# A change to a kernel

A Trainium2 kernel in raw Bass. Each change is traced through the code before it is run; then its result is given, and at the end why.

## The inputs

From the reference program:

~~~python
D_MODEL = 1024
BATCH = 1
SEQ = 1024
DEPTH = 2
D_MIX = D_MODEL
A_WIDTH = D_MIX // 2
A_GROUPS = 8
A_GDIM = A_WIDTH // A_GROUPS
CHUNK = 128
B_HEADS = 8
HEAD_DIM = (D_MIX - A_WIDTH) // B_HEADS
B_WIDTH = B_HEADS * HEAD_DIM
IDX_HEADS = 8
IDX_DIM = HEAD_DIM
TOPK_MAX = 256
Q_BLOCK = 128
ROPE_THETA = 10000.0
LN_EPS = 1e-5
ALPHA = (2.0 * DEPTH) ** 0.25
BETA = (8.0 * DEPTH) ** -0.25
SPLITS = (A_WIDTH, A_WIDTH, A_WIDTH, B_WIDTH, HEAD_DIM, HEAD_DIM, B_WIDTH,
          IDX_HEADS * IDX_DIM, IDX_DIM, IDX_HEADS)
D_IN = sum(SPLITS)
SPLIT_POINTS = tuple(int(p) for p in np.cumsum(SPLITS)[:-1])
DEPTH_2 = 1
GRID_W = 64
PLE_DIM = 256
ATT_HEADS = 8
ATT_KV_HEADS = 2
HEAD_DIM_2 = 128
DN_HEADS = 8
DN_DK = 128
DN_DV = 128
CONV_K = 5
CHUNK_2 = 64
EPS = 1e-6
ATT_W = ATT_HEADS * HEAD_DIM_2
KV_W = ATT_KV_HEADS * HEAD_DIM_2
DN_KW = DN_HEADS * DN_DK
DN_VW = DN_HEADS * DN_DV
_drawn_inputs = setup_inputs
def setup_inputs(seed=0):
    out = dict(first_inputs(seed))
    for name, value in second_inputs(seed + 1).items():
        if name != "x":
            out[name + "_2"] = value
    return out
def setup_inputs(seed=0):
    import zlib
    import numpy as np
    out = dict(_drawn_inputs(seed))
    spreads = {}
    factors = {'v_norm_g': 8.0,
     'v_norm_b': 8.0,
     'b_spatial': 8.0,
     'norm_pre_2': 2.885,
     'q_norm_2': 8.0,
     'k_norm_2': 8.0,
     'dn_norm_2': 21.26,
     'norm_post_2': 13.985,
     'ple_norm_2': 18.176}
    for name, (base, spread) in spreads.items():
        noise = np.random.default_rng([zlib.crc32(name.encode()), seed]).standard_normal(out[name].shape)
        drawn = base * np.exp(spread * noise) if base else spread * noise
        out[name] = __import__('jax').numpy.asarray(drawn.astype(out[name].dtype))
    for name, factor in factors.items():
        out[name] = (out[name] * factor).astype(out[name].dtype)
    return out
~~~

## The kernel

This version passes the check below. Parts that the changes do not touch are left out, as marked.

~~~python
from contextlib import ExitStack
import numpy as np
import concourse.bass as bass
from concourse import mybir
F32 = mybir.dt.float32
F32R = mybir.dt.float32r
I32 = mybir.dt.int32
U32 = mybir.dt.uint32
ALU = mybir.AluOpType
ACT = mybir.ActivationFunctionType
AX = mybir.AxisListType.X
P = 128
# ... lines 13 to 76 left out
class Core:
    def __init__(self, nc, t, keep):
        self.nc, self.t, self.keep, self.n = nc, t, keep, 0
        self.sems = []
        self.out_stored = [nc.alloc_semaphore(f"out_stored{i}") for i in range(3)]
# ... lines 82 to 163 left out
class FirstTile:
    def __init__(self, k, ctx, l):
# ... lines 166 to 174 left out
        (self.s_x, self.s_w, self.s_st, self.s_mv, self.s_pow, self.s_rstd, self.s_xn, self.s_xT, self.s_hf) = (
# ... lines 176 to 184 left out
    def stats(self, dve):
        dve.wait_ge(self.s_x, 16)
        for i in range(2):
            dve.bn_stats(self.st[:, i, :], self.x[:, i * HALF:(i + 1) * HALF]).then_inc(self.s_st, 1)
        dve.wait_ge(self.s_st, 2)
# ... lines 190 to 211 left out
class InputsAhead:
    def __init__(self, k, ctx):
# ... lines 214 to 221 left out
        (self.s_np, self.s_sx, self.s_pow, self.s_rx, self.s_xn, self.s_xT, self.s_hf, self.s_hi, self.s_lo, self.s_st,
# ... lines 223 to 279 left out
    def store_h(self, sp):
        sp.wait_ge(self.s_hf, 1)
        sp.dma_start(self.k.t["hTd"][:, :, 0:P], self.hf[:, :].rearrange("p (c q) -> p c q", q=P)).then_inc(self.s_st, 16)
# ... lines 283 to 293 left out
        whole = k.sb(ctx, "whole", [P, 2, NT, HD // 2], I32)
# ... lines 295 to 571 left out
def stage_select(k, l, h, block):
# ... lines 573 to 584 left out
    with ExitStack() as ctx:
        ring = h.qs[:, :, :].rearrange("p r (x n) -> p r x n", x=2)
        RING, STAGING, LEAD, TMP = HEADS, 3, 2, 4
# ... lines 588 to 609 left out
        s_st = [k.sem(f"stored{i}") for i in range(TMP)]
# ... lines 611 to 690 left out
        def _(act):
# ... lines 692 to 705 left out
            def store(u):
# ... lines 707 to 713 left out
                act.dma_start(dst, tmp[u % TMP][:, :]).then_inc(s_st[u % TMP], 16)
            def evacuate(units):
                for u in units:
                    c, m = divmod(u, NT)
                    act.wait_ge(s_mm, u + 1)
                    if u >= TMP:
                        act.wait_ge(s_st[u % TMP], 16 * (u // TMP))
# ... lines 721 to 814 left out
            for i in BLOCKS:
                keys = (i + 1) * P
                o = SC_OFF[i - FREE_BLOCKS]
                acc = h.score[:, o:o + keys]
                for hd in range(HEADS):
                    dve.wait_ge(s_relu, n + 1)
                    if hd:
                        dve.wait_ge(s_acc, n)
                        dve.scalar_tensor_tensor(acc, rbuf[n % 2][:, 0:keys], h.widx[:, i, hd:hd + 1], acc,
                                                 ALU.mult, ALU.add).then_inc(s_acc, 1)
                    else:
                        dve.tensor_scalar(acc, rbuf[n % 2][:, 0:keys], h.widx[:, i, hd:hd + 1], None,
                                          ALU.mult).then_inc(s_acc, 1)
                    n += 1
                dve.wait_ge(s_acc, n)
                link(dve.tensor_tensor(acc[:, i * P:keys], acc[:, i * P:keys], k.cst[:, C_CAUS:C_CAUS + P], ALU.add))
            spans = [h.score[:, SC_OFF[b]:SC_OFF[b + 1]] for b in range(NB)]
            sizes = [SC_OFF[b + 1] - SC_OFF[b] for b in range(NB)]
            def count(op, scalars, blocks):
                for b in blocks:
                    s1 = scalars if isinstance(scalars, float) else scalars[:, b:b + 1]
                    ins = dve.tensor_scalar(junk[:, SC_OFF[b]:SC_OFF[b + 1]], spans[b], s1, 0.0, op, ALU.add,
                                            accum_out=cnt[:, b:b + 1])
                link(ins)
            def finish(blocks):
                cols = slice(blocks[0], blocks[-1] + 1)
                thr = cur[:, :].bitcast(F32)
                link(dve.tensor_tensor(thr[:, cols], thr[:, cols], sgn[:, cols], ALU.mult))
                for b in blocks:
                    ins = dve.tensor_scalar(spans[b], spans[b], sgn[:, b:b + 1], None, ALU.mult)
                link(ins)
                count(ALU.is_gt, thr, blocks)
                link(dve.tensor_scalar(need[:, cols], cnt[:, cols], -1.0, float(TOP), ALU.mult, ALU.add))
                equal, rank = rbuf
                for b in blocks:
                    m = sizes[b]
                    link(dve.tensor_scalar(equal[:, 0:m], spans[b], thr[:, b:b + 1], None, ALU.is_equal))
                    link(dve.tensor_tensor_scan(rank[:, 0:m], equal[:, 0:m], equal[:, 0:m], 0.0, ALU.add, ALU.max))
                    link(dve.scalar_tensor_tensor(equal[:, 0:m], rank[:, 0:m], need[:, b:b + 1], equal[:, 0:m],
                                                  ALU.is_le, ALU.mult))
                    link(dve.scalar_tensor_tensor(equal[:, 0:m], spans[b], thr[:, b:b + 1], equal[:, 0:m],
                                                  ALU.is_gt, ALU.add))
                    link(dve.tensor_scalar(spans[b], equal[:, 0:m], -1.0, -NEG, ALU.add, ALU.mult))
            count(ALU.is_ge, 0.0, range(NB))
            link(dve.tensor_scalar(cnt[:, :], cnt[:, :], float(TOP), None, ALU.is_ge))
            for b in range(NB):
                other = float(sizes[b] - TOP + 1)
                ins = dve.tensor_scalar(need[:, b:b + 1], cnt[:, b:b + 1], float(TOP) - other, other, ALU.mult, ALU.add)
            link(dve.tensor_scalar(sgn[:, :], cnt[:, :], 2.0, -1.0, ALU.mult, ALU.add))
            for b in reversed(range(NB)):
                ins = dve.tensor_scalar(spans[b], spans[b], sgn[:, b:b + 1], None, ALU.mult)
            link(ins)
            both = h.score[:, SC_OFF[OWN]:SC_OFF[NB]]
            for b in range(2):
                dve.tensor_scalar(wneed[:, b:b + 1], need[:, OWN + b:OWN + b + 1], 2.0, -float(sizes[OWN + b]),
                                  ALU.mult, ALU.add)
            link(dve.tensor_scalar(low.bitcast(U32), both.bitcast(U32), 0xFFFF, None, ALU.bitwise_and))
            link(dve.tensor_tensor(key[:, :].bitcast(U32), both.bitcast(U32), low.bitcast(U32), ALU.bitwise_xor))
            dve.tensor_copy(low, low.bitcast(I32))
            dve.tensor_copy(key[:, :], key[:, :].bitcast(I32)).then_inc(s_key, 1)
            own = range(OWN)
            link(dve.memset(cur[:, :], 0))
            for bit in range(30, -1, -1):
                link(dve.tensor_scalar(cand[:, 0:OWN], cur[:, 0:OWN], 1 << bit, None, ALU.bitwise_or))
                count(ALU.is_ge, cand[:, :].bitcast(F32), own)
                link(dve.tensor_tensor(kept[:, 0:OWN], cnt[:, 0:OWN], need[:, 0:OWN], ALU.is_ge))
                link(dve.copy_predicated(cur[:, 0:OWN], kept[:, 0:OWN], cand[:, 0:OWN]))
            dve.wait_ge(s_rest, 1)
            finish(own)
            dve.wait_ge(s_found, 1)
            dve.tensor_scalar(cand[:, OWN:NB].bitcast(I32), whigh[:, :], -1.0, 32768.0, ALU.mult, ALU.add)
            link(dve.tensor_scalar(kept[:, OWN:NB].bitcast(I32), wlow[:, :], -1.0, 0.5, ALU.mult, ALU.add))
            link(dve.tensor_tensor(cur[:, OWN:NB], cand[:, OWN:NB], kept[:, OWN:NB], ALU.bitwise_or))
            finish(range(OWN, NB))
        done = Store()
        done.s_mm, done.early, done.all = s_mm, PRE_TILES, NT * len(CHUNKS)
        done.s_lo, done.slices = s_lo, PRE + SLICES
        done.s_ev, done.s_st, done.TMP = s_ev, s_st, TMP
    return done
def stage_attend(k, l, h, block, done, following):
# ... lines 895 to 901 stand in the diff
    ROWS = GH // 2 * P
    with ExitStack() as ctx:
        zb = [k.sb(ctx, f"zb{i}_{l}", [P, 4, P]) for i in range(2)]
        yb = [k.sb(ctx, f"yb{i}_{l}", [P, 4, P]) for i in range(2)]
        ya = [k.sb(ctx, f"ya{i}_{l}", [P, 4, P]) for i in range(VT)]
        free_bias = k.sb(ctx, f"free_bias_{l}", [P, FREE_BLOCKS * P])
        pm = [k.sb(ctx, f"pm{i}_{l}", [P, SEQ]) for i in range(PM)]
        pT = [k.sb(ctx, f"pT{i}_{l}", [P, NT, 2, GH // 2, P]) for i in range(2)]
        mx = k.sb(ctx, f"mx_{l}", [P, N])
        nm = k.sb(ctx, f"nm_{l}", [P, N])
        rs = k.sb(ctx, f"rs_{l}", [P, N])
        ri = k.sb(ctx, f"ri_{l}", [P, N])
        gq = [k.sb(ctx, f"gq{i}_{l}", [P, HALF]) for i in range(2)]
        sq = [k.sb(ctx, f"gsq{i}_{l}", [P, HEADS, 2, HD]) for i in range(2)]
        cosq = k.sb(ctx, f"gcos_{l}", [P, HEADS, 2, HD // 2])
        sinq = k.sb(ctx, f"gsin_{l}", [P, HEADS, 2, HD // 2])
        za = [k.sb(ctx, f"gza{i}_{l}", [P, HALF]) for i in range(2)]
        ws = k.sb(ctx, f"ws_{l}", [P, GROUPS, P])
        gv = k.sb(ctx, f"gv_{l}", [P, VT, HALF])
        wmT = k.sb(ctx, f"wmT_{l}", [P, GROUPS, P])
        bs = k.sb(ctx, f"bs_{l}", [P, GROUPS])
        vg = k.sb(ctx, f"vg_{l}", [P, 2, A_W])
        uz = k.sb(ctx, f"guz_{l}", [P, VT, HALF])
        st = k.sb(ctx, f"gst_{l}", [P, VT, 6])
        mv = k.sb(ctx, f"gmv_{l}", [P, 2, VT, 2])
        rstd = k.sb(ctx, f"grstd_{l}", [P, 2, VT])
        power = k.sb(ctx, f"gpow_{l}", [P, VT])
        s_qk, s_msk, s_nm, s_exp, s_ri, s_T, s_pT, s_pv, s_km, s_zs, s_y, s_ch = (k.sem(n) for n in (
            "scores", "masked", "neg_max", "exps", "inverse_sums", "turned", "turned_kept", "values", "mix_kept",
            "z_times_values", "y_b", "dve_chain"))
        s_in, s_hi, s_lo, s_mv, s_rstd, s_vc, s_vg, s_vn, s_uz, s_wm, s_mix, s_pow = (k.sem(n) for n in (
            "inputs", "q_hi", "q_lo", "mean_var", "rstd", "v_centred", "v_scaled", "v_normed", "u_times_z", "w_masked",
            "mixed", "power"))
        s_q = [k.sem(f"q_loaded{i}") for i in range(2)]
        s_zb = [k.sem(f"zb_loaded{i}") for i in range(2)]
        s_za = [k.sem(f"za_loaded{i}") for i in range(2)]
        s_v, s_u, s_ws = k.sem("v_loaded"), k.sem("u_loaded"), k.sem("w_spatial_loaded")
        s_bst = [k.sem(f"y_b_stored{i}") for i in range(2)]
        s_ast = [k.sem(f"y_a_stored{i}") for i in range(2)]
        def parts(p):
            return [range(a, min(a + 4, TILE[p] + 1)) for a in range(0, TILE[p] + 1, 4)]
        def q_after(n):
            return n // HEADS + 2 if n % HEADS == 6 and n // HEADS + 2 < NT else None
        def y_after(n):
            i, hd = divmod(n, HEADS)
            return VT * (i // 3 - 1) + hd - 2 if i in (4, 7) and 2 <= hd < 2 + VT else None
        def mix_after(n):
            i, hd = divmod(n, HEADS)
            return (i // 3 - 1, hd // 2) if i in (3, 6) and hd % 2 == 0 else None
        def values_after(n):
            return (n // GH - 1, n % GH - 1) if n >= GH and n % GH else None
        turn_at, extra_at = [6], []
        for n in range(N):
            extra_at.append(turn_at[n] + len(parts(n // HEADS)))
            turn_at.append(extra_at[n] + (2 if q_after(n) is not None else 0) + (1 if y_after(n) is not None else 0))
        def q_turn(m):
            return 4 * m if m < 2 else extra_at[HEADS * (m - 2) + 6]
        def y_turn(m):
            b, j = divmod(m, VT)
            return extra_at[HEADS * (4 + 3 * b) + 2 + j]
        @block.sync
        def _(sp):
            def load_q(m):
                if m >= 2:
                    sp.wait_ge(s_lo, m - 1)
                sp.dma_start(gq[m % 2][:, :], t["pj"][0, :, TILE[m], :]).then_inc(s_q[m % 2], 16)
            def load_zb(i):
                if i >= 2:
                    sp.wait_ge(s_y, 2 * (i - 1))
                cols = slice(TILE[i] * P, (TILE[i] + 1) * P)
                sp.dma_start(zb[i % 2][:, :, :], t["pj_zbT"][:, :, cols]).then_inc(s_zb[i % 2], 16)
            def load_za(m):
                if m >= 2:
                    sp.wait_ge(s_uz, m - 1)
                sp.dma_start(za[m % 2][:, :], t["pj"][2, :, m, :]).then_inc(s_za[m % 2], 16)
            def load_v(b):
                if b:
                    sp.wait_ge(s_mix, 4 * b)
                sp.dma_start(gv[:, :, :], t["pj"][1, :, VT * b:VT * (b + 1), :]).then_inc(s_v, 16)
            def load_u(b):
# ... lines 982 to 984 left out
            def store_b(i):
                sp.wait_ge(s_y, 2 * (i + 1))
                cols = slice(TILE[i] * P, (TILE[i] + 1) * P)
# ... lines 988 to 992 left out
            for i in range(done.TMP):
                sp.wait_ge(done.s_st[i], 16 * (NT // done.TMP))
# ... lines 995 to 1000 left out
            for i in range(done.TMP):
                sp.wait_ge(done.s_st[i], 16 * (done.all // done.TMP))
# ... lines 1003 to 1012 left out
            for i in range(NT):
# ... lines 1014 to 1033 left out
                if i == 6:
# ... lines 1035 to 1038 left out
                    for p in range(following.LEAD):
                        m = following.ORDER[p]
                        sp.wait_ge(s_ast[m % 2], 16 * (m // 2 + 1))
                        sp.wait_ge(s_bst[TILE.index(m) % 2], 16 * (TILE.index(m) // 2 + 1))
# ... lines 1043 to 1045 left out
        def _(pe):
            ident = k.cst[:, C_ID:C_ID + P]
            def scores(n):
                p, hd = divmod(n, HEADS)
                i = TILE[p]
# ... lines 1051 to 1099 left out
            def values(v, slot):
                i = TILE[v // 2]
# ... lines 1102 to 1134 left out
        def _(act):
            def exps(n):
                keys = (TILE[n // HEADS] + 1) * P
# ... lines 1138 to 1153 left out
            def keep_q(m):
                for q in range(2):
                    src = turned(q_turn(m) + q)
                    act.activation(h.qs[:, 4 * q:4 * q + 4, TILE[m] * P:(TILE[m] + 1) * P], src, ACT.Copy).then_inc(s_pT, 1)
# ... lines 1158 to 1208 left out
        def _(dve):
            link = chainer(dve, s_ch)
            def rope_products(m):
                dve.wait_ge(s_q[m % 2], 16 * (m // 2 + 1))
                src = gq[m % 2][:, :].rearrange("p (h a d) -> p h a d", h=HEADS, a=2)
                cos, sin = k.rope[:, 0, TILE[m]], k.rope[:, 1, TILE[m]]
# ... lines 1215 to 1225 left out
            def mask(n):
                i = TILE[n // HEADS]
# ... lines 1228 to 1235 left out
                                         mx[:, n:n + 1]).then_inc(s_msk, 1)
                dve.wait_ge(s_msk, n + 1)
                dve.tensor_scalar(nm[:, n:n + 1], mx[:, n:n + 1], -scale, None, ALU.mult).then_inc(s_nm, 1)
            def invert(v):
                dve.wait_ge(s_exp, GH * (v + 1))
                dve.reciprocal(ri[:, GH * v:GH * (v + 1)], rs[:, GH * v:GH * (v + 1)]).then_inc(s_ri, 1)
            def gate(v):
                i, x = divmod(v, 2)
                dve.wait_ge(s_pv, v + 1)
                if x == 0:
                    dve.wait_ge(s_zb[i % 2], 16 * (i // 2 + 1))
                    if i >= 2:
                        dve.wait_ge(s_bst[i % 2], 16 * (i // 2))
                dst = yb[i % 2][:, 2 * x:2 * x + 2, :]
                both = ps[:, 6, :].rearrange("p (w j q) -> p w j q", w=2, j=GH // 2)
                dve.tensor_tensor(dst, both[:, 0], zb[i % 2][:, 2 * x:2 * x + 2, :], ALU.mult).then_inc(s_zs, 1)
                dve.wait_ge(s_zs, v + 1)
                dve.tensor_tensor(dst, dst, both[:, 1], ALU.mult).then_inc(s_y, 1)
            def keep_mixed(b, j):
                dve.wait_ge(s_mix, 4 * b + j + 1)
                dve.wait_ge(s_uz, VT * (b + 1))
                for x in range(2):
                    g = 2 * j + x
                    dst = uz[:, :, g * GD:(g + 1) * GD]
                    ins = dve.scalar_tensor_tensor(dst, ps[:, 7, 256 * x:256 * (x + 1)]
                                                   .rearrange("p (c d) -> p c d", c=VT), bs[:, g:g + 1], dst,
                                                   ALU.add, ALU.mult)
                ins.then_inc(s_km, 1)
            def v_stats(b, j):
                dve.wait_ge(s_v, 16 * (b + 1))
                link(dve.bn_stats(st[:, j, :], gv[:, j, :]))
                if j == VT - 1:
                    for m in range(VT):
                        ins = dve.bn_aggr(mv[:, b, m, :], st[:, m:m + 1, :])
                    ins.then_inc(s_mv, 1)
            def centre(b, j):
                dve.wait_ge(s_rstd, b + 1)
                dve.tensor_scalar(gv[:, j, :], gv[:, j, :], mv[:, b, j, 0:1], rstd[:, b, j:j + 1],
                                  ALU.subtract, ALU.mult).then_inc(s_vc, 1)
            def times_z(b, j):
                m = VT * b + j
                dve.wait_ge(s_u, 16 * (b + 1))
                dve.wait_ge(s_za[m % 2], 16 * (m // 2 + 1))
                dve.tensor_tensor(uz[:, j, :], uz[:, j, :], za[m % 2][:, :], ALU.mult).then_inc(s_uz, 1)
            rope_products(0)
            rope_sum(0)
            rope_products(1)
            rope_sum(1)
            dve.wait_ge(done.s_mm, done.all)
            dve.memset(free_bias[:, :], 0.0)
            link(dve.engine_nop())
            link(dve.tensor_copy(free_bias[:, (FREE_BLOCKS - 1) * P:], k.cst[:, C_CAUS:C_CAUS + P]))
            for n in range(AHEAD):
                mask(n)
            dve.wait_ge(s_in, 48)
            for n in range(N):
                i, hd = divmod(n, HEADS)
                if n + AHEAD < N:
                    mask(n + AHEAD)
                if n % GH == GH - 1:
                    invert(n // GH)
                if n >= 2 * GH and n % GH == 0:
                    gate(n // GH - 2)
                if n and mix_after(n - 1) is not None:
                    keep_mixed(*mix_after(n - 1))
                if i + 2 < NT and hd == 0:
                    rope_products(i + 2)
                if i + 2 < NT and hd == 1:
                    rope_sum(i + 2)
                if i in (1, 4) and hd >= 4:
                    v_stats(i // 3, hd - 4)
                if i in (2, 5) and hd < 4:
                    centre(i // 3, hd)
                if i in (2, 5) and hd >= 4:
                    times_z(i // 3, hd - 4)
            for v in range(N // GH - 2, N // GH):
                gate(v)
        following.s_bst, following.s_ast, following.stores = s_bst, s_ast, NT // 2
        following.s_qk, following.scores, following.s_msk = s_qk, N, s_msk
        following.s_pv, following.values = s_pv, N // GH
# ... lines 1316 to 1322 stand in the diff
        self.stg = [k.nc.alloc_sbuf_tensor_at(f"ostg{i}_{l}", [P, D], F32, offset=base + self.STG_AT + 4 * D * i)
                    for i in range(self.EARLY_W)]
        self.SMALL_AT = self.STG_AT + 4 * D * self.EARLY_W
        self.yf = [k.nc.alloc_sbuf_tensor_at(f"oyf_early{i}_{l}", [P, KC, P], F32,
                                             offset=base + self.SMALL_AT + 256 + 4 * D * i) for i in range(self.LEAD)]
        self.s_wl = [k.sem(f"w_loaded{i}") for i in range(self.STAGING)]
        self.s_yl = [k.sem(f"early_y_loaded{i}") for i in range(self.LEAD)]
    def load_w(self, sp, slices):
        for kc in slices:
            sp.dma_start(self.stg[kc % self.STAGING][:, :], self.k.t["w_out"][self.l, kc * P:(kc + 1) * P, :]).then_inc(
                self.s_wl[kc % self.STAGING], 16)
    def load_y(self, sp, p):
        m = self.ORDER[p]
        sp.dma_start(self.yf[p][:, :, :], self.k.t["yTd"][:, :, m * P:(m + 1) * P]).then_inc(self.s_yl[p], 16)
def stage_first_output(k, l, x_in, x_out, first, ahead, block, begun):
    nc, t, ps = k.nc, k.t, k.ps
    with ExitStack() as ctx:
        w = k.sb(ctx, f"w_out_{l}", [P, 2, KC, D], F32R)
        STAGING, LEAD, SLOTS, ORDER = begun.STAGING, begun.LEAD, 4, begun.ORDER
        YF, YS = 2, 3 if ahead else 4
        gb = k.sb(ctx, f"ogb_{l}", [P, 2, D])
        xb = [k.sb(ctx, f"oxb0_{l}", [P, D])]
        yf = [k.sb(ctx, f"oyf{i}_{l}", [P, KC, P]) for i in range(YF)]
        ys = [k.sb(ctx, f"oys{i}_{l}", [P, 2, KC, P], F32R) for i in range(3)]
        zb = [k.sb(ctx, f"ozb{i}_{l}", [P, D]) for i in range(3)]
        xb.append(k.sb(ctx, f"oxb1_{l}", [P, D]))
        begun.stg.append(k.sb(ctx, f"ostg3_{l}", [P, D]))
        stg = begun.stg
        k.sb(ctx, f"opad_{l}", [P, (begun.base + begun.STG_AT - nc.sbuf_base) // 4])
        k.sb(ctx, f"oheld_{l}", [P, begun.EARLY_W * D])
        s_wl = begun.s_wl
        if ahead:
            ahead.lend(stg)
        s_yl = [k.sem(f"y_loaded{i}") for i in range(YF)]
        s_whi, s_wlo, s_yhi, s_ylo = (k.sem(n) for n in ("w_hi", "w_lo", "y_hi", "y_lo"))
        st = k.sb(ctx, f"ost_{l}", [P, 2, 6])
        mv = k.sb(ctx, f"omv_{l}", [P, NT, 2])
        rstd = k.sb(ctx, f"orstd_{l}", [P, NT])
        power = k.sb(ctx, f"opow_{l}", [P, 1])
        assert nc.sbuf_base <= begun.base + begun.SMALL_AT + 256
        if YS > 3:
            k.sb(ctx, f"oheld_small_{l}", [P, (begun.base + begun.SMALL_AT + 256 - nc.sbuf_base) // 4])
            ys.append(k.sb(ctx, f"oys3_{l}", [P, 2, KC, P], F32R))
        s_gb, s_mm, s_g, s_mv, s_rstd, s_pow, s_o, s_ch = (k.sem(n) for n in (
            "gb_loaded", "projected", "gated", "mean_var", "rstd", "pool_chain", "done",
            "dve_chain"))
        s_x = [k.sem(f"x_loaded{i}") for i in range(2)]
        s_st = [k.sem(f"x_stored{i}") for i in range(3)]
        @block.sync
        def _(sp):
            def load_y(n):
                if n >= LEAD + YF:
                    sp.wait_ge(s_ylo, n - YF + 1)
                m = ORDER[n]
                sp.dma_start(yf[n % YF][:, :, :], t["yTd"][:, :, m * P:(m + 1) * P]).then_inc(s_yl[n % YF], 16)
            sp.wait_ge(begun.s_pv, begun.values)
            for kc in range(begun.EARLY_W, KC):
                if kc >= STAGING:
                    sp.wait_ge(s_wlo, kc - STAGING + 1)
                begun.load_w(sp, (kc,))
                if kc == STAGING:
                    for i in range(2):
                        sp.wait_ge(begun.s_bst[i], 16 * begun.stores)
                        sp.wait_ge(begun.s_ast[i], 16 * begun.stores)
                    load_y(LEAD)
                    load_y(LEAD + 1)
            sp.dma_start(gb[:, 0, :], t["ln_g"][l:l + 1, :].to_broadcast([P, D])).then_inc(s_gb, 16)
            sp.dma_start(gb[:, 1, :], t["ln_b"][l:l + 1, :].to_broadcast([P, D])).then_inc(s_gb, 16)
            def load_x(n):
                m = ORDER[n]
                sp.dma_start(xb[n % 2][:, :], x_in[m * P:(m + 1) * P, :]).then_inc(s_x[n % 2], 16)
            load_x(0)
            for n in range(NT + 1):
                if n:
                    sp.wait_ge(s_mv, n)
                if 1 < n < NT - LEAD:
                    load_y(n + LEAD)
                if n + 1 < NT:
                    load_x(n + 1)
                if ahead and n == NT:
                    ahead.store_h(sp)
                if n:
                    sp.wait_ge(s_o, n)
                    m = ORDER[n - 1]
                    sp.dma_start(x_out[m * P:(m + 1) * P, :], zb[(n - 1) % 3][:, :]).then_inc(s_st[(n - 1) % 3], 16)
                if first and n == 3:
                    first.load_w(sp)
                if first and n == 5:
                    sp.wait_ge(s_st[0], 32)
                    first.load_x(sp, x_out)
                if ahead and n == 3:
                    sp.wait_ge(s_st[0], 16)
                    sp.wait_ge(s_wlo, KC)
                    ahead.load_x(sp, 1)
                    ahead.load_npre(sp)
                    for v in range(4):
                        ahead.load_w(sp, v)
                if ahead and n == 5:
                    sp.wait_ge(s_st[0], 32)
                    ahead.load_x(sp, 0)
                if ahead and n in (5, 6):
                    ahead.load_w(sp, 2 * n - 6)
                    ahead.load_w(sp, 2 * n - 5)
            for i in range(3):
                sp.wait_ge(s_st[i], 16 * len(range(i, NT, 3)))
            if ahead:
                sp.wait_ge(ahead.s_st, 16)
        @block.tensor
        def _(pe):
            def part(n, kc):
                for x, (a, b) in enumerate(((0, 0), (0, 1), (1, 0))):
                    for half in range(2):
                        mm = pe.matmul(ps[:, 2 * (n % SLOTS) + half, :], ys[n % YS][:, a, kc, :],
                                       w[:, b, kc, half * HALF:(half + 1) * HALF],
                                       start=(kc == 0 and x == 0), stop=(kc == KC - 1 and x == 2))
                if kc == KC - 1:
                    mm.then_inc(s_mm, 1)
            pe.wait_ge(begun.s_msk, begun.scores)
            pe.wait_ge(begun.s_pT, begun.turns)
            pe.wait_ge(begun.s_y, begun.values)
            for kc in range(KC):
                pe.wait_ge(s_wlo, kc + 1)
                for n in range(LEAD):
                    if kc == 0:
                        pe.wait_ge(s_ylo, n + 1)
                    part(n, kc)
            for n in range(LEAD, NT):
                pe.wait_ge(s_ylo, n + 1)
                if n >= SLOTS:
                    pe.wait_ge(s_g, n - SLOTS + 1)
                for kc in range(KC):
                    part(n, kc)
            if first:
                pe.wait_ge(s_g, NT - SLOTS + 1)
                first.turn(pe)
            if ahead:
                pe.wait_ge(s_g, NT - SLOTS + 1)
                ahead.turn(pe)
        @block.scalar
        def _(act):
            def y_hi(n):
                if n < LEAD:
                    act.wait_ge(begun.s_yl[n], 16)
                else:
                    act.wait_ge(s_yl[n % YF], 16 * (len(range(LEAD + (n - LEAD) % YF, n + 1, YF))))
                if n == 1:
                    act.wait_ge(begun.s_pv, begun.values)
                if n == LEAD:
                    act.wait_ge(s_ylo, LEAD)
                if n >= YS:
                    act.wait_ge(s_mm, n - YS + 1)
                act.activation(ys[n % YS][:, 0], (begun.yf[n] if n < LEAD else yf[n % YF])[:, :, :], ACT.Copy).then_inc(s_yhi, 1)
            act.wait_ge(begun.s_qk, begun.scores)
            for kc in range(KC):
                if kc < LEAD:
                    y_hi(kc)
                act.wait_ge(s_wl[kc % STAGING], 16 * (kc // STAGING + 1))
                act.activation(w[:, 0, kc, :], stg[kc % STAGING][:, :], ACT.Copy).then_inc(s_whi, 1)
            for n in range(LEAD, NT):
                y_hi(n)
                if ahead and n == NT - 2:
                    for v in range(4):
                        ahead.w_hi(act, v)
            if first:
                first.modulate(act)
            if ahead:
                ahead.square(act, 0)
                ahead.square(act, 1)
                for v in range(4, KC):
                    ahead.w_hi(act, v)
                ahead.scale(act)
        @block.gpsimd
        def _(pool):
            pool.memset(power[:, :], -0.5).then_inc(s_pow, 1)
            def y_lo(n):
                pool.wait_ge(s_yhi, n + 1)
                pool.tensor_tensor(ys[n % YS][:, 1], (begun.yf[n] if n < LEAD else yf[n % YF])[:, :, :],
                                   ys[n % YS][:, 0].bitcast(F32), ALU.subtract).then_inc(s_ylo, 1)
            for n in range(LEAD):
                y_lo(n)
            for n in range(NT):
                if n + LEAD < NT:
# ... lines 1505 to 1517 left out
        def _(dve):
# ... lines 1519 to 1523 left out
            for n in range(NT + 1):
# ... lines 1525 to 1530 left out
                if n < NT:
                    z = zb[n % 3]
                    if n >= 3:
                        dve.wait_ge(s_st[n % 3], 16 * (n // 3))
# ... lines 1535 to 1554 left out
def stage_attention_inputs(k, a, ahead):
# ... lines 1556 to 1563 left out
    with ExitStack() as ctx:
# ... lines 1565 to 1590 left out
        s_st = [k.sem(f"h_stored{i}") for i in range(2)]
        block = ctx.enter_context(nc.Block())
        def unit(n, c):
            return UNITS.index((n, c))
# ... lines 1595 to 1599 left out
        def _(sp):
# ... lines 1601 to 1612 left out
            def store_h(n):
                sp.wait_ge(s_hf, n)
                sp.dma_start(t["hTd"][:, :, n * P:(n + 1) * P], hf[n % 2][:, :, :]).then_inc(s_st[n % 2], 16)
# ... lines 1616 to 1632 left out
            for i in range(2):
                sp.wait_ge(s_st[i], 16 * len(range(1, NT)[(i + 1) % 2::2]))
# ... lines 1635 to 1705 left out
        def _(act):
# ... lines 1707 to 1712 left out
            def scale_h(n):
                act.wait_ge(s_xT, n)
                if n >= 3:
                    act.wait_ge(s_lo, n - 2)
                    act.wait_ge(s_st[n % 2], 16 * ((n - 1) // 2))
# ... lines 1718 to 2043 left out
def stage_branch(k, yT, w_branch, gate_off, silu_off, mix_out, y_in=None, mix_in=None, ahead=None, conv=None, first=None):
# ... lines 2045 to 2048 left out
    RING, STAGING, LEAD, TMP, U = 4, 3, 2, 3, 8
    SLICES = len(kinds) * KC
    DONE = 1 if first else 0
    with ExitStack() as ctx:
        hs = k.sb(ctx, f"bhs{tag}", [P, 2, KC, SEQ], F32R)
        mixT = k.sb(ctx, f"bmix{tag}", [P, KC, SEQ])
        ring = k.sb(ctx, f"bring{tag}", [P, RING, 2, HALF], F32R)
# ... lines 2056 to 2062 left out
        s_used, s_mm, s_act, s_sm, s_in, s_mul, s_add, s_st = (k.sem(n) for n in (
# ... lines 2064 to 2075 left out
        def _(sp):
# ... lines 2077 to 2110 left out
            for f in range(KC):
                sp.wait_ge(s_add, 2 * f + 2)
                sp.dma_start(mix_out[:, f, kept:], mixT[:, f, kept:]).then_inc(s_st, 16)
            sp.wait_ge(s_st, 16 * KC)
# ... lines 2115 to 2381 left out
        last = Store()
# ... lines 2383 to 2850 left out
        last.column, last.s_mm, last.s_raw, last.s_cv, last.s_T, last.s_vk = C - 1, s_mm, s_raw, s_cv, s_T, s_vk
# ... lines 2852 to 2869 left out
        S = pair("dstate", HG, D2)
# ... lines 2871 to 3487 left out
def stage_mix_out(k, x3, wg, kept):
    nc, t, ps = k.nc, k.t, k.ps
    THREE = ((0, 0), (0, 1), (1, 0))
    LEAD, SLOTS, STAGING, SLICES = kept.TILES, 4, 3, 2 * KC
# ... lines 3492 to 3631 left out
def stage_ple(k, x3, wg):
# ... lines 3633 to 3635 left out
    with ExitStack() as ctx:
# ... lines 3637 to 3651 left out
        s_st = k.out_stored
# ... lines 3653 to 3656 left out
        def _(sp):
# ... lines 3658 to 3660 left out
            for n in range(NT):
                sp.wait_ge(s_o, n + 1)
                sp.dma_start(t["out"][0, n * P:(n + 1) * P, :], m[n % 3][:, :]).then_inc(s_st[n % 3], 16)
            for i in range(3):
                sp.wait_ge(s_st[i], 16 * len(range(i, NT, 3)))
# ... lines 3666 to 3746 left out
        def _(dve):
# ... lines 3748 to 3762 left out
            for n in range(NT + 1):
                if n < NT:
                    dve.wait_ge(s_sg, n + 1)
                    dve.wait_ge(s_e, n + 1)
                    if n >= 3:
                        dve.wait_ge(s_st[n % 3], 16 * (n // 3))
# ... lines 3769 to 3898 left out
~~~

## The check

Each version is built for the chip and then run in the instruction-level simulator with its race detector on. The run must end, and the outputs must be finite and agree with the reference within bounds. A version can fail by a data race, a semaphore race, a deadlock, NaN or inf, wrong values, a read of memory that it has not written, or a refusal by the build. The simulator fills memory that was never written with NaN and refuses most reads of bytes that still belong to an earlier tile. The race detector takes semaphore waits and drains, with what follows from them, as order. Queue order serves between TensorE's matmuls and transposes, except in the row-tile case below; on another engine it does not order a compute instruction's write after an earlier compute instruction's read, whatever the distance. It also counts as data races, when nothing orders them, two engines on one PSUM bank and 32-partition quadrant, reads included; two matmuls from different row tiles of one tiling mode into one bank and quadrant; and two Pool instructions in which different Q7 cores both read or both write the same 16 partitions, the cores being counted from each operand's start partition. A wait on an engine's compute instruction covers its earlier compute instructions. Most reads of SBUF or PSUM bytes last written under another tensor's name are refused, padding included.

## Change 1, to the kernel above

~~~diff
--- before.py
+++ after.py
@@ -895,7 +895,7 @@
     nc, t, ps = k.nc, k.t, k.ps
     N = NT * HEADS
     PM, AHEAD, GH = 5, 4, 4
-    TILE = (1, 2, 3, 4, 5, 6, 7, 0)
+    TILE = (0, 1, 2, 3, 4, 5, 6, 7)
     VT = NT // 2
     scale = float(HD ** -0.5)
     VALUE_SLOTS = 3
@@ -1316,7 +1316,7 @@
         following.s_y, following.s_pT, following.turns = s_y, s_pT, turn_at[N]
 class OutputAhead:
     LEAD, EARLY_W, STAGING = 3, 3, 4
-    ORDER = (1, 2, 3, 0, 4, 5, 6, 7)
+    ORDER = (0, 1, 2, 3, 4, 5, 6, 7)
     STG_AT = 4 * (HEADS * SEQ + 2 * SEQ + NT * 2 * HD + NT * HEADS + SC_OFF[-1]) + 4 * (17408 + 512)
     def __init__(self, k, l, base):
         self.k, self.l, self.base = k, l, base
~~~

### Trace

1. The diff has two hunks.
 - `TILE` in `stage_attend` becomes the identity. It indexes q, zb and yb tiles, `parts`, `turn_at`, `mask`, the columns of `h.qs`, and `s_q`, `s_zb`, `s_bst` by position.
 - `ORDER` in `OutputAhead` becomes the identity. It picks tiles for `load_y`, `load_x` and the `x_out` stores; semaphores `s_yl`, `s_x`, `s_st` go by position n.

2. TILE, turn counting. `parts(p)` gives ceil((TILE[p]+1)/4) ranges, and `turn_at`, `extra_at`, `q_turn` and `y_turn` derive from it. For p=0 there is one range of one key block, so `extra_at[0]=7` and n=6 adds two q turns for m=2. For p=3 it is one range of four; for p=7 two ranges. The old order had tile 0 at p=7. Both producers and consumers use the same lists, so the printed counts stay consistent. The bodies of `scores`, `values` and `exps` are left out.

3. TILE, score data. Could `mask(0)` read a bias not ready yet? `free_bias` is 256 columns wide, zeroed and then given the causal block, with `link` before `for n in range(AHEAD): mask(n)`. The DVE stream of `stage_select` runs `finish` before this in the same block. The slice inside `mask` is left out; the data it can use exist.

4. TILE, q columns. `keep_q(0)` now writes columns 0:128 of `h.qs` instead of 128:256. `ring` views `h.qs` as two halves of 512 columns per row, so both lie in the x=0 half of every row, and the same reuse condition covers either. Later tiles write disjoint columns.

5. Early y loads. At i == 6, p=0,1,2 give m=0,1,2. `s_bst[TILE.index(m) % 2]` takes positions 0,1,2 with targets 16,16,32, as before. `s_ast[m % 2]` takes tiles 0,1,2 with targets 16,16,32; the matching stores of batch 0 precede. These waits move with the data. For n≥3 `load_y` follows waits for all `begun.stores` on both semaphores. This closes.

6. `stage_first_output`, stores. On SP, iteration n stores `m = ORDER[n - 1]` and increments `s_st[(n - 1) % 3]`.
 - Old: n=1 stores tile 1 on `s_st[0]`, n=2 tile 2 on `s_st[1]`, n=3 tile 3 on `s_st[2]`, n=4 tile 0 on `s_st[0]`.
 - New: n=1 stores tile 0 on `s_st[0]`, n=2 tile 1 on `s_st[1]`, n=3 tile 2 on `s_st[2]`, n=4 tile 3 on `s_st[0]`.

7. Does `first.load_x(sp, x_out)` still follow its store? It waits `s_st[0]` ≥ 32 at n == 5, which covers positions 0 and 3, now tiles 0 and 3. `FirstTile` prepares the first tile, so tile 0 is covered, with spare.

8. Does the `ahead` load follow its store? At n == 3 the code is `sp.wait_ge(s_st[0], 16)`, `sp.wait_ge(s_wlo, KC)`, `ahead.load_x(sp, 1)`. At n == 5 it is `sp.wait_ge(s_st[0], 32)`, `ahead.load_x(sp, 0)`. The body of `InputsAhead.load_x` is left out. The waits fit the old order exactly, with argument 1 as tile 1 (position 0, value 16) and argument 0 as tile 0 (position 3, value 32). `store_h` writes columns `0:P`, and `square` takes 0 and 1, which agrees with tile numbers.

9. With the new order, 16 on `s_st[0]` proves only tile 0. Tile 1's store was issued at n=2 and completes on `s_st[1]`. Does something else order it? SP has waited `s_mv` and `s_o` up to 3, both DVE work for positions 0 to 2. DVE first waits `s_st[1]` when n=4 reuses `zb[1]`, and n=3 only waits `s_st[0]`. `s_wlo` concerns weights. The same SP queue does not help: the Trainium skill's DMA page says a DMA that reads bytes an earlier DMA writes needs the first one's completion semaphore. So the load of rows 128:256 of `x_out` is unordered with their store.

10. The load of tile 0 at n == 5 is over-covered. The final waits count positions only and hold. `zb`, `ys` and `xb` slots go by n and are unaffected.

11. Weighing: attention's use of `TILE` follows its lists. The output stage hides the old order in literal waits on `s_st[0]`. The tile 1 load has no wait on `s_st[1]`, on any schedule, so a DRAM race detector should report it where the second half's inputs are loaded ahead. The remaining doubt is the unseen body of `ahead.load_x`. Forecast: a data race on `x_out`.

Verdict before the run: it fails with a data race (chance of passing: 7 in 100).

### Result

The version failed with a data race.

~~~text
RaceCondition: Single-core race (core 0)
READ(x2) without proper synchronization with prior op WRITE(x2) that updates x_stored1_525 to 16, but this READ only waited on x_stored1_525 >= 0 since its last clear or decrement (8 increments before that are not counted). Both are SDMA packets (numbered per (queue, engine) ring, over the whole run, in the order their producers registered them): prior is packets on HWDGE queue of SP (qSPDynamicHW) engines 0,1,2,3,4,5,6,7,8,9,10,11,12,13,14,15 (#317 on engine 0); current is packets on HWDGE queue of SP (qSPDynamicHW) engines 0,1,2,3,4,5,6,7,8,9,10,11,12,13,14,15 (#321 on engine 0): same ring ( [cut]
Prior Instruction I-13634 :  SP DMACopy wait:S[done_520]>=2 out=[dt.float32@x2_set+131072:[[1024, 128], [1, 1024]]] in=[dt.float32@ozb1_1_set:[[1024, 128], [1, 1024]]] queue=qSPDynamicHW mode=Copy oob_is_err=True cce_op=AluOpType.bypass single_packet=False ant_dge_precooked=True  update:S[x_stored1_525]+=16
Current Instruction I-13643 :  SP DMACopy wait:S[w_lo_507]>=8 out=[dt.float32@fx1_set:[[1024, 128], [1, 1024]]] in=[dt.float32@x2_set+131072:[[1024, 128], [1, 1024]]] queue=qSPDynamicHW mode=Copy oob_is_err=True cce_op=AluOpType.bypass single_packet=False ant_dge_precooked=True  update:S[ahead_x_loaded1_484]+=16
~~~

## Trying a fix

Step 9 found it: `x_stored1_525` is `s_st[1]`, offset 131072 is row 128 of `x2`, and I-13643 is `ahead.load_x(sp, 1)`. The new `ORDER` puts tile 1 at position 1, so this load's wait must name `s_st[1]`. Other printed waits still cover their tiles.

~~~diff
--- before.py
+++ after.py
@@ -1412,5 +1412,5 @@
                     first.load_x(sp, x_out)
                 if ahead and n == 3:
-                    sp.wait_ge(s_st[0], 16)
+                    sp.wait_ge(s_st[1], 16)
                     sp.wait_ge(s_wlo, KC)
                     ahead.load_x(sp, 1)
~~~

Tile 1's store is issued at n == 2, so waiting for 16 on `s_st[1]` at n == 3 can end and orders the load. The next increment there, at n == 5, follows this wait. Tile 0's load keeps 32 on `s_st[0]`, and DVE still waits 16 there before `zb[0]` is rewritten, so increments stay ordered. No space or count changes. The remaining risk is a later fault in left-out code, or wrong values; a pass is likely. Chance of passing: 91 in 100.

The patched version passed the check.

The pass confirms that waiting on `s_st[1]` orders tile 1's load, with both identity orders kept; the patched version was not run on a chip. The patch cures the fault and gives up no part of the change. The wait is still a literal tied to `ORDER`. The two waits for 32 on `s_st[0]` were left in place: they also wait for position 3, while tile 0 now needs only 16.

## Why change 1 failed

The rule, from the Trainium skill's DMA page: a DMA that reads what an earlier DMA wrote must wait for that DMA's completion semaphore. Being on the same queue does not make the write land first, so a chip is exposed too.

Before the change `ORDER[0]` was 1, so `sp.wait_ge(s_st[0], 16)` at n == 3 named tile 1's own store.

The trace in hindsight. Step 9 decided it, after step 6 listed which tile each store semaphore counts. The result settles step 8's doubt about the left-out body of `InputsAhead.load_x`: argument 1 does read tile 1's rows. Step 3's 256 columns rests on `FREE_BLOCKS`, whose value is not printed, and steps 2 to 5 lean in part on left-out bodies of `scores`, `mask`, `exps` and the store code. The lines that raise `s_mv` and `s_o` are left out too: step 9's placing of both on DVE, and the fix's claim that increments on `s_st[0]` stay ordered, rest on them. The patched version keeps both identity orders and changes one wait, so the check accepts the attention stage with the new `TILE`. Step 7's finding that tile 0 stays covered agrees with the pass, which left the waits for 32 as they were.

To carry over. When a processing order is permuted and stores rotate over several semaphores by position, recompute for every literal wait guarding a reload by tile number which position, semaphore and count now belong to that tile.
